# A change to a kernel

A Trainium2 kernel in raw Bass. Each change is traced through the code before it is run; then its result is given, and at the end why.

## The inputs

From the reference program:

~~~python
D_MODEL = 1024
BATCH = 1
SEQ = 1024
DEPTH = 2
GRID_W = 64
CTX_LEN = 256
HEAD_DIM = 64
A_HEADS = 8
A_KV_HEADS = 2
WINDOW = 128
A_BLOCK = 128
A_WIDTH = A_HEADS * HEAD_DIM
A_KV_WIDTH = A_KV_HEADS * HEAD_DIM
A_IN = A_WIDTH + 2 * A_KV_WIDTH
B_GROUPS = 8
B_WIDTH = 512
B_GROUP_DIM = B_WIDTH // B_GROUPS
CHUNK = 128
AB_IN = A_IN + 2 * B_WIDTH
AB_OUT = A_WIDTH + B_WIDTH
C_HEADS = 16
C_WIDTH = C_HEADS * HEAD_DIM
NA_ROWS = 8
NA_COLS = 16
NA_COL_BLOCK = 16
NA_KEY_COLS = 32
RPB_R = 2 * NA_ROWS - 1
RPB_C = 2 * NA_COLS - 1
D_FF = 4 * D_MODEL
ROPE_BASE = 10000.0
LN_EPS = 1e-5
NEG_INF = -1e30
DEEPNORM_ALPHA = (2 * DEPTH) ** 0.25
DEEPNORM_BETA = (8 * DEPTH) ** -0.25
N_EVEN = (DEPTH + 1) // 2
N_ODD = DEPTH // 2
kernel_name = 'hybrid_window_gmlp_natten_prefix_dit'
_drawn_inputs = setup_inputs
def setup_inputs(seed: int = 0) -> dict:
    key = jax.random.key(seed)
    ks = jax.random.split(key, 24)
    f32 = jnp.float32
    def nrm(k, shape, scale):
        return jax.random.normal(k, shape, f32) * scale
    return {
        'x': nrm(ks[0], (BATCH, SEQ, D_MODEL), 1.0),
        'c': nrm(ks[1], (BATCH, D_MODEL), 1.0),
        'ctx': nrm(ks[2], (BATCH, CTX_LEN, D_MODEL), 1.0),
        'c_ctx': nrm(ks[3], (D_MODEL,), 1.0),
        'w_mod': nrm(ks[4], (DEPTH, D_MODEL, 6 * D_MODEL), 0.5 * D_MODEL ** -0.5),
        'b_mod': nrm(ks[5], (DEPTH, 6 * D_MODEL), 0.02),
        'ab_w_in': nrm(ks[6], (N_EVEN, D_MODEL, AB_IN), D_MODEL ** -0.5),
        'a_sink': nrm(ks[7], (N_EVEN, A_HEADS), 1.0),
        'b_ln_g': 1.0 + nrm(ks[8], (N_EVEN, B_WIDTH), 0.02),
        'b_ln_b': nrm(ks[9], (N_EVEN, B_WIDTH), 0.02),
        'b_ws': nrm(ks[10], (N_EVEN, B_GROUPS, CHUNK, CHUNK), CHUNK ** -0.5),
        'b_bs': 1.0 + nrm(ks[11], (N_EVEN, B_GROUPS, CHUNK), 0.02),
        'ab_w_out': nrm(ks[12], (N_EVEN, AB_OUT, D_MODEL), DEEPNORM_BETA * AB_OUT ** -0.5),
        'c_w_in': nrm(ks[13], (N_ODD, D_MODEL, 3 * C_WIDTH), D_MODEL ** -0.5),
        'c_rpb': nrm(ks[14], (N_ODD, C_HEADS, RPB_R, RPB_C), 0.1),
        'c_w_out': nrm(ks[15], (N_ODD, C_WIDTH, D_MODEL), DEEPNORM_BETA * C_WIDTH ** -0.5),
        'ln1_g': 1.0 + nrm(ks[16], (DEPTH, D_MODEL), 0.02),
        'ln1_b': nrm(ks[17], (DEPTH, D_MODEL), 0.02),
        'mlp_w1': nrm(ks[18], (DEPTH, D_MODEL, D_FF), D_MODEL ** -0.5),
        'mlp_w2': nrm(ks[19], (DEPTH, D_FF, D_MODEL), DEEPNORM_BETA * D_FF ** -0.5),
        'ln2_g': 1.0 + nrm(ks[20], (DEPTH, D_MODEL), 0.02),
        'ln2_b': nrm(ks[21], (DEPTH, D_MODEL), 0.02),
    }
def setup_inputs(seed=0):
    import zlib
    import numpy as np
    out = dict(_drawn_inputs(seed))
    spreads = {}
    factors = {'ctx': 5.439,
     'b_mod': 3.33,
     'a_sink': 64.0,
     'b_ln_g': 61.98,
     'b_ln_b': 61.028,
     'b_bs': 62.104,
     'c_rpb': 64.0}
    for name, (base, spread) in spreads.items():
        noise = np.random.default_rng([zlib.crc32(name.encode()), seed]).standard_normal(out[name].shape)
        drawn = base * np.exp(spread * noise) if base else spread * noise
        out[name] = jnp.asarray(drawn.astype(out[name].dtype))
    for name, factor in factors.items():
        out[name] = (out[name] * factor).astype(out[name].dtype)
    return out
~~~

## The kernel

This version passes the check below. Parts that the changes do not touch are left out, as marked.

~~~python
import numpy as np
import concourse.bass as bass
from concourse import mybir
F32 = mybir.dt.float32
F32R = mybir.dt.float32r
ALU = mybir.AluOpType
ACT = mybir.ActivationFunctionType
AXX = mybir.AxisListType.X
P = 128
D = 1024
KT = D // P
SEQ, CTX = 1024, 256
TOK = SEQ + CTX
XT, CT = SEQ // P, CTX // P
DEPTH = 2
HD = 64
FF = 4 * D
FC = 256
NCH = FF // FC
# ... lines 20 to 26 left out
SH_A, SC_A, G_A, SH_M, SC_M, G_M = range(6)
# ... lines 28 to 68 left out
def stage_modulation(nc, io, k):
# ... lines 70 to 76 left out
    s_silu, s_tr, s_col, s_mm, s_add, s_turn, s_mod = [k.sem(f"mod_{x}") for x in ("silu", "tr", "col", "mm", "add", "turn", "mod")]
    s_part = [k.sem(f"mod_w{kt}") for kt in range(KT)]
    with nc.Block() as block:
        @block.sync
        def _(sp):
            sp.dma_start(crow[0:KT, :], io["c"].rearrange("a (k p) -> (a k) p", p=P)).then_inc(s_in, 16)
            sp.dma_start(crow[KT:2 * KT, :], io["c_ctx"].rearrange("(k p) -> k p", p=P)).then_inc(s_in, 16)
            for name, t in (("ident", k.ident), ("eps", k.eps)):
# ... lines 85 to 120 left out
        def _(dve):
# ... lines 122 to 126 left out
            dve.tensor_tensor(mrow[0:ROWS4, :], k.bank[1][0:ROWS4, :], brow[0:ROWS4, :], ALU.add).then_inc(s_add, 1)
            dve.wait_ge(s_turn, 1)
            for half in range(2):
                dst, src, plus = mod_columns(k, 0, half, k.bank[2])
                dve.tensor_scalar(dst, src, plus, None, ALU.add).then_inc(s_mod, 1)
# ... lines 132 to 136 left out
def mod_columns(k, batch, half, bank):
    layer, at = batch // 3, batch % 3 * 16 + 8 * half
    part = batch % 3 * 2 + half
    src = bank.rearrange("p (j q e) -> p q j e", q=QUAD, e=32)[:, 2 * half:2 * half + 2, :, 0:2]
# ... lines 141 to 144 left out
def stage_rows(nc, io, k, layer, kind):
    tag = f"r{layer}{kind}"
    sb = Place(nc, tag, k.after_ht)
    tiles = XT if (layer == DEPTH - 1 and kind) else XT + CT
# ... lines 149 to 153 left out
    if kind == 1:
        wh, wl = sb("wh", [P, KT, D], F32R), sb("wl", [P, KT, D], F32R)
        raw = sb("raw", [P, 2, D])
# ... lines 157 to 159 left out
    if kind < 2:
        xin = sb("xin", [P, xbuf, D])
    res = sb("res", [P, nbuf, D])
    modt = sb("modt", [P, mbuf, KT, P])
    if kind:
        lng, lnb = sb("lng", [P, D]), sb("lnb", [P, D])
    if kind == 2:
        rstd, nbias = sb("rstd", [P, 2, tiles]), sb("nbias", [P, tiles])
    if kind == 1:
        gate = sb("gate", [P, 2, D])
        stats, mv = sb("stats", [P, 2, 2, 6]), sb("mv", [P, 2, 2])
        rstd = sb("rstd", [P, 2, 2])
    if kind == 1:
        raww = nc.alloc_sbuf_tensor_at(f"{tag}_raww", [P, KT, D], F32, offset=shared)
        assert shared + KT * D * 4 <= sb.at
# ... lines 175 to 197 left out
    with nc.Block() as block:
        @block.sync
        def _(sp):
# ... lines 201 to 212 left out
            if kind:
                sp.dma_start(lng[:, :], bass.AP(tensor=io[f"ln{ln}_g"].tensor, offset=layer * D, ap=[[0, P], [1, D]])).then_inc(s_row, 16)
                sp.dma_start(lnb[:, :], bass.AP(tensor=io[f"ln{ln}_b"].tensor, offset=layer * D, ap=[[0, P], [1, D]])).then_inc(s_row, 16)
# ... lines 216 to 243 left out
        def _(pool):
            if kind:
                pool.wait_ge(s_row, 64 if kind == 1 else 32)
            for t in range(0, tiles, 2 if last else 1):
                if last:
                    pool.wait_ge(s_norm, t + 1)
                    pool.tensor_tensor(res[:, t % nbuf, :], res[:, t % nbuf, :], lng[:, :], ALU.mult).then_inc(s_g, 1)
                elif kind == 1:
                    r = res[:, t % nbuf, :]
                    pool.wait_ge(s_dve, C * t + 6)
                    pool.tensor_tensor(r, r, lng[:, :], ALU.mult).then_inc(s_g, 1)
                    pool.wait_ge(s_g, t + 1)
                    pool.tensor_tensor(r, r, lnb[:, :], ALU.add).then_inc(s_b, 1)
        @block.scalar
        def _(act):
# ... lines 259 to 263 left out
            def modulate(t):
# ... lines 265 to 267 left out
                for j in range(KT):
                    col = lambda part: k.mod[:, next_layer, part * KT + j, cond(t):cond(t) + 1]
                    a = act.activation(modt[:, t % mbuf, j, :], k.bank[4 + 2 * (t % 2) + j // 4][:, (j % 4) * P:(j % 4 + 1) * P], ACT.Identity,
                                       scale=col(msc), bias=col(msh))
# ... lines 272 to 283 left out
            if kind == 2:
                act.activation(rstd[:, 0, :], k.mv[:, 0:tiles, 1], ACT.Sqrt, bias=k.eps[:, 0:1]).then_inc(s_std, 1)
            for t in range(tiles):
                if kind == 1 and t + 1 < tiles:
                    high(t + 1)
                if last:
# ... lines 290 to 293 left out
                    act.activation(res[:, t % nbuf, :], y[:, t, :], ACT.Identity, scale=rstd[:, 1, t:t + 1],
                                   bias=nbias[:, t:t + 1]).then_inc(s_norm, 1)
                elif kind == 2:
                    modulate(t)
                elif kind == 1:
                    act.wait_ge(s_dve, C * t + 4)
                    act.activation(rstd[:, t % 2, 0:1], mv[:, t % 2, 1:2], ACT.Sqrt, bias=k.eps[:, 0:1]).then_inc(s_std, 1)
# ... lines 301 to 307 left out
        def _(dve):
            k.clear_last(dve)
            def low(t):
# ... lines 311 to 313 left out
                dve.tensor_tensor(catl[:, t % 2, :, :].rearrange("p j q -> p (j q)"), raw[:, t % 2, :],
                                  f32(cath[:, t % 2, :, :].rearrange("p j q -> p (j q)")), ALU.subtract).then_inc(s_low, 1)
            def split_ht(t):
# ... lines 317 to 320 left out
                for (lo, src_of), (hi, _) in zip(placed(k.htl, t), placed(k.hth, t)):
                    a = dve.tensor_tensor(lo, src_of(modt[:, t % mbuf, :, :]), f32(hi), ALU.subtract)
                a.then_inc(s_hl, 1)
            if kind == 1:
                low(0)
                for u in range(KT):
                    dve.wait_ge(s_whigh, u + 1)
                    dve.tensor_tensor(wl[:, u, :], raww[:, u, :], f32(wh[:, u, :]), ALU.subtract).then_inc(s_wlow, 1)
            if kind == 2:
# ... lines 330 to 333 left out
                if last:
                    dve.scalar_tensor_tensor(out=nbias[:, :], in0=k.mv[:, 0:tiles, 0], scalar=-1.0, in1=rstd[:, 1, :],
                                             op0=ALU.mult, op1=ALU.mult).then_inc(s_dve, 1)
                    for t in [t ^ 1 for t in range(tiles)]:
                        r = res[:, t % nbuf, :]
                        if t % 2:
                            dve.wait_ge(s_norm, t + 1)
                            dve.tensor_tensor(r, r, lng[:, :], ALU.mult).then_inc(s_odd, 1)
# ... lines 342 to 344 left out
                        dve.tensor_tensor(r, r, lnb[:, :], ALU.add).then_inc(s_b, 1)
                    return
                for t in range(tiles + 2):
                    if t < tiles:
# ... lines 349 to 352 left out
                        dve.scalar_tensor_tensor(out=r, in0=y[:, t, :], scalar=k.mv[:, t, 0:1], in1=lng[:, :],
                                                 op0=ALU.subtract, op1=ALU.mult).then_inc(s_dve, 1)
                        dve.wait_ge(s_dve, t + 2)
                        dve.scalar_tensor_tensor(out=r, in0=r, scalar=rstd[:, 1, t:t + 1], in1=lnb[:, :],
                                                 op0=ALU.mult, op1=ALU.add).then_inc(s_b, 1)
# ... lines 358 to 362 left out
            for t in range(tiles):
                if kind == 1 and t + 1 < tiles:
                    low(t + 1)
                if kind:
# ... lines 367 to 373 left out
                    for half in range(2):
                        i = dve.tensor_tensor(r[:, half * 512:half * 512 + 512], k.bank[b + half][:, :],
                                              g[:, half * 512:half * 512 + 512], ALU.mult)
# ... lines 377 to 379 left out
                    dve.scalar_tensor_tensor(out=r, in0=xin[:, t % xbuf, :], scalar=ALPHA, in1=r, op0=ALU.mult,
                                             op1=ALU.add).then_inc(s_dve, 1)
                    dve.wait_ge(s_dve, n + 2)
                    for half in range(2):
                        i = dve.bn_stats(stats[:, t % 2, half, :], r[:, half * 512:half * 512 + 512])
                    i.then_inc(s_dve, 1)
                    dve.wait_ge(s_dve, n + 3)
                    dve.bn_aggr(mv[:, t % 2, :], stats[:, t % 2, :, :].rearrange("p a b -> p (a b)")).then_inc(s_dve, 1)
# ... lines 388 to 392 left out
                    dve.tensor_scalar(r, r, mv[:, t % 2, 0:1], rstd[:, t % 2, 1:2], ALU.subtract, ALU.mult).then_inc(s_dve, 1)
# ... lines 394 to 399 left out
        def _(pe):
# ... lines 401 to 408 left out
            for t in range(tiles):
                if kind == 1:
                    if t >= 2:
                        pe.wait_ge(s_dve, C * (t - 2) + 1)
                    for kt in range(KT):
# ... lines 414 to 417 left out
                        for half in range(2):
                            n = slice(half * 512, half * 512 + 512)
                            o = k.bank[2 * (t % 2) + half][:, :]
# ... lines 421 to 432 left out
def stage_window(nc, io, k):
# ... lines 434 to 477 left out
    s_clear, s_brow, s_mm, s_add, s_turn, s_mod, s_gate = [sem(x) for x in ("clear", "brow", "mm", "add", "turn", "mod", "gate")]
# ... lines 479 to 482 left out
    SCORE_A, SCORE_B = k.pair[0], k.pair[1]
# ... lines 484 to 530 left out
    with nc.Block() as block:
# ... lines 532 to 649 left out
        def _(act):
# ... lines 651 to 669 left out
            def high(g):
# ... lines 671 to 682 left out
                else:
                    act.activation(qh[:, a:a + n], x, ACT.Copy, scale=HD ** -0.5).then_inc(s_hi, 1)
            def exps(n):
                keys = P * len(layout(unit(n)[1])[2]) + 1
                for hh in range(2):
                    act.wait_ge(s_max, 2 * n + hh + 1)
                    x, sm = sx[:, n % 2, hh, 0:keys], small[:, n % 2, hh, :]
                    act.activation(x, x, ACT.Exp, bias=sm[:, 0:1], scale=-1.0, accum_out=sm[:, 1:2]).then_inc(s_exp, 1)
# ... lines 691 to 743 left out
        def _(dve):
            k.clear_last(dve)
            def split(kind, it):
                dve.wait_ge(s_high[kind], it + 1)
                src, dst, h = raw[kind][:, :, :], wl[kind][:, :, :], f32(wh[kind][:, :, :])
                if kind == "v":
                    dve.tensor_tensor(dst, src, h, ALU.subtract).then_inc(s_low[kind], 1)
# ... lines 751 to 754 left out
                for e in range(2):
                    i = dve.tensor_tensor(dst[:, :, e, :], src[:, :, e, :], h[:, :, e, :], ALU.subtract)
                i.then_inc(s_low[kind], 1)
            def rotate(g):
# ... lines 759 to 765 left out
                dve.tensor_tensor(t1[:, 0:n], xq[:, 0:n], rc[:, a:a + n], ALU.mult).then_inc(s_rot, 1)
                for qd in range(4):
                    o, x = slice(32 * (qd ^ 1), 32 * (qd ^ 1) + 32), slice(32 * qd, 32 * qd + 32)
                    i = dve.tensor_tensor(t2[o, 0:n], xq[x, 0:n], rs[x, a:a + n], ALU.mult)
                i.then_inc(s_rot, 1)
                dve.wait_ge(s_rot, c + 2)
                dve.tensor_tensor(rot[:, 0:n], t1[:, 0:n], t2[:, 0:n], ALU.add).then_inc(s_rot, 1)
            def low(g):
# ... lines 774 to 780 left out
                if kind == "k":
                    dve.tensor_tensor(kl[:, a:a + n], x, f32(kh[:, a:a + n]), ALU.subtract).then_inc(s_lo, 1)
                else:
                    dve.scalar_tensor_tensor(out=ql[:, a:a + n], in0=x, scalar=HD ** -0.5, in1=f32(qh[:, a:a + n]),
                                             op0=ALU.mult, op1=ALU.subtract).then_inc(s_lo, 1)
# ... lines 786 to 789 left out
            def maxima(n):
# ... lines 791 to 798 left out
                for hh, two in enumerate((SCORE_A, SCORE_B)):
                    sm = small[:, n % 2, hh, :]
                    dve.tensor_tensor_reduce(sx[:, n % 2, hh, 0:keys], two[:, at:at + keys], table(hh, t), -1.0, 3.0e38,
                                             ALU.add, ALU.min, sm[:, 0:1]).then_inc(s_max, 1)
# ... lines 803 to 810 left out
            def normalise(n):
                keys = P * len(layout(unit(n)[1])[2])
                for hh in range(2):
# ... lines 814 to 817 left out
                    dve.tensor_scalar(x, x, sm[:, 2:3], None, ALU.mult).then_inc(s_p, 1)
            def mod_rows(b):
# ... lines 820 to 824 left out
                dve.tensor_tensor(mrow[0:ROWS4, :], BESIDE[0:ROWS4, :], brow[0:ROWS4, :], ALU.add).then_inc(s_add, 1)
            def mod_parts(b):
                dve.wait_ge(s_turn, b)
                for half in range(2):
                    dst, src, plus = mod_columns(k, b, half, BESIDE)
                    dve.tensor_scalar(dst, src, plus, None, ALU.add).then_inc(s_mod, 1)
# ... lines 831 to 844 left out
            for n in range(N + 1):
# ... lines 846 to 863 left out
                for u in gate_splits.get(n, ()):
                    dve.wait_ge(s_ghigh, u + 1)
                    dve.tensor_tensor(gwl[:, u % 4, :, :], graw[:, u % 2, :, :], f32(gwh[:, u % 4, :, :]), ALU.subtract).then_inc(s_glow, 1)
# ... lines 867 to 1010 left out
def stage_mix(nc, io, k):
    sb = Place(nc, "gate", k.after_ht)
    T = XT + CT
# ... lines 1014 to 1019 left out
    stats, mv, rstd = sb("stats", [P, 2, 6]), sb("mv", [P, T, 2]), sb("rstd", [P, 2, T])
# ... lines 1021 to 1027 left out
    with nc.Block() as block:
# ... lines 1029 to 1045 left out
        def _(act):
# ... lines 1047 to 1050 left out
            act.activation(rstd[:, 0, :], mv[:, :, 1], ACT.Sqrt, bias=k.eps[:, 0:1]).then_inc(s_std, 1)
# ... lines 1052 to 1060 left out
        def _(pool):
            pool.wait_ge(s_in, 64)
            for t in range(0, T, 2):
                x = vn[:, t, :]
                pool.wait_ge(s_dve, t // 2 * 3 + 2)
                pool.tensor_tensor(x, x, lng[:, :], ALU.mult).then_inc(s_ln, 1)
                pool.wait_ge(s_ln, t + 1)
                pool.tensor_tensor(x, x, lnb[:, :], ALU.add).then_inc(s_ln, 1)
        @block.vector
        def _(dve):
            k.clear_last(dve)
            for t in range(T):
                dve.wait_ge(s_gelu, t + 1)
                dve.bn_stats(stats[:, t % 2, :], gv[:, t, :]).then_inc(s_stat, 1)
                dve.wait_ge(s_stat, 2 * t + 1)
                dve.bn_aggr(mv[:, t, :], stats[:, t % 2, :]).then_inc(s_stat, 1)
                if t == 3:
                    dve.wait_ge(s_wst, 1)
                    for half in range(2):
                        dve.tensor_copy(wst[:, 4 * half:4 * half + 4, :], k.bank[4 + half][:, :].rearrange("p (g q) -> p g q", q=P)).then_inc(s_wsc, 1)
# ... lines 1081 to 1085 left out
            def combine(t):
# ... lines 1087 to 1091 left out
                for half in range(2):
                    dve.tensor_tensor(bo[:, t % 2, 256 * half:256 * (half + 1)].rearrange("p (g c) -> p g c", g=4),
                                      k.bank[2 * e + half][:, :].rearrange("p (g e c) -> p g e c", g=4, e=2)[:, :, t % 2, :],
                                      bst[:, 4 * half:4 * half + 4].unsqueeze(2).broadcast_to([P, 4, 64]), ALU.add).then_inc(s_bo, 1)
                dve.wait_ge(s_bo, B * t + 2)
                dve.wait_ge(s_gelu_u, t + 1)
                dve.tensor_tensor(bo[:, t % 2, :], bo[:, t % 2, :], uu[:, t, :], ALU.mult).then_inc(s_bo, 1)
            for t in range(0, T, 2):
                n = t // 2 * 3 + 1
                dve.tensor_scalar(vn[:, t, :], gv[:, t, :], mv[:, t, 0:1], rstd[:, 1, t:t + 1], ALU.subtract, ALU.mult).then_inc(s_dve, 1)
                dve.scalar_tensor_tensor(out=vn[:, t + 1, :], in0=gv[:, t + 1, :], scalar=mv[:, t + 1, 0:1], in1=lng[:, :],
                                         op0=ALU.subtract, op1=ALU.mult).then_inc(s_dve, 1)
                dve.wait_ge(s_dve, n + 2)
                dve.scalar_tensor_tensor(out=vn[:, t + 1, :], in0=vn[:, t + 1, :], scalar=rstd[:, 1, t + 1:t + 2], in1=lnb[:, :],
                                         op0=ALU.mult, op1=ALU.add).then_inc(s_dve, 1)
# ... lines 1107 to 1140 left out
def stage_attention(nc, io, k):
# ... lines 1142 to 1172 left out
    SCORE_A, SCORE_B = k.pair[0], k.pair[1]
# ... lines 1174 to 1213 left out
    with nc.Block() as block:
        @block.sync
        def _(sp):
            def weights(kind, it):
                if it:
                    sp.wait_ge(s_low[kind], it)
                col = "qkv".index(kind) * D + it * P
# ... lines 1221 to 1250 left out
        def _(pool):
# ... lines 1252 to 1256 left out
            for it in range(G):
# ... lines 1258 to 1261 left out
                for hh in range(2):
                    pool.tensor_tensor(tab[:, hh, W:W + 3 * P].rearrange("p (b r c) -> p b r c", b=3, c=BLK),
                                       skew[:, hh, :, 0:3 * BLK].rearrange("p r (b c) -> p b r c", b=3),
                                       rowm[:, :].rearrange("p (b r c) -> p b r c", b=3, c=BLK), ALU.add).then_inc(s_edge, 1)
# ... lines 1266 to 1268 left out
                for hh in range(2):
                    pool.tensor_tensor(tab[:, hh, 0:3 * P], tab[:, hh, W:W + 3 * P], colm[:, :], ALU.add).then_inc(s_mid, 1)
        @block.scalar
        def _(act):
# ... lines 1273 to 1277 left out
            def high(g):
# ... lines 1279 to 1285 left out
                else:
                    act.activation(qh[:, it % 2, a:a + n], x, ACT.Copy, scale=HD ** -0.5).then_inc(s_hi, 1)
            def exps(n):
                keys = P * len(layout(unit(n)[1])[2])
                for hh in range(2):
                    act.wait_ge(s_max, 2 * n + hh + 1)
                    x, sm = sx[:, n % 2, hh, 0:keys], small[:, n % 2, hh, :]
                    act.activation(x, x, ACT.Exp, bias=sm[:, 0:1], scale=-1.0, accum_out=sm[:, 1:2]).then_inc(s_exp, 1)
# ... lines 1294 to 1323 left out
        def _(dve):
            k.clear_last(dve)
            def split(kind, it):
                dve.wait_ge(s_high[kind], it + 1)
                dve.tensor_tensor(wl[kind][:, :, :], raw[kind][:, :, :], f32(wh[kind][:, :, :]), ALU.subtract).then_inc(s_low[kind], 1)
            def low(g):
# ... lines 1330 to 1334 left out
                if kind == "k":
                    dve.tensor_tensor(kl[:, it % KB, a:a + n], x, f32(kh[:, it % KB, a:a + n]), ALU.subtract).then_inc(s_lo, 1)
                else:
                    dve.scalar_tensor_tensor(out=ql[:, it % 2, a:a + n], in0=x, scalar=HD ** -0.5, in1=f32(qh[:, it % 2, a:a + n]),
                                             op0=ALU.mult, op1=ALU.subtract).then_inc(s_lo, 1)
# ... lines 1340 to 1343 left out
            def maxima(n):
# ... lines 1345 to 1354 left out
                for hh, two in enumerate((SCORE_A, SCORE_B)):
                    sm = small[:, n % 2, hh, :]
                    dve.tensor_tensor_reduce(sx[:, n % 2, hh, 0:keys], two[:, at:at + keys], table(hh, t), -1.0, 3.0e38,
                                             ALU.add, ALU.min, sm[:, 0:1]).then_inc(s_max, 1)
# ... lines 1359 to 1366 left out
            def normalise(n):
                keys = P * len(layout(unit(n)[1])[2])
                for hh in range(2):
# ... lines 1370 to 1373 left out
                    dve.tensor_scalar(x, x, sm[:, 2:3], None, ALU.mult).then_inc(s_p, 1)
# ... lines 1375 to 1500 left out
def stage_block(nc, io, k, layer):
    tiles = XT + CT if layer == 0 else XT
# ... lines 1503 to 1506 left out
    wh, wl = rb("wh", [P, KT, D], F32R), rb("wl", [P, KT, D], F32R)
    raw = rb("raw", [P, 2, D])
    cath, catl = rb("cath", [P, 2, KT, P], F32R), rb("catl", [P, 2, KT, P], F32R)
    shared = rb.at
    xres = rb("xin", [P, 1, D])
    res = rb("res", [P, 2, D])
    modt = rb("modt", [P, 1, KT, P])
    lng, lnb = rb("lng", [P, D]), rb("lnb", [P, D])
    rgate = rb("gate", [P, 2, D])
    rstats, rmv, rstd = rb("stats", [P, 2, 2, 6]), rb("mv", [P, 2, 2]), rb("rstd", [P, 2, 2])
    raww = nc.alloc_sbuf_tensor_at(f"{rtag}_raww", [P, KT, D], F32, offset=shared)
    assert shared + KT * D * 4 <= rb.at
# ... lines 1519 to 1522 left out
    s_dve, s_std, s_g, s_b, s_tr, s_mod, s_hh, s_hl, s_half = [rsem(x) for x in ("dve", "std", "g", "b", "tr", "mod", "hh", "hl", "half")]
# ... lines 1524 to 1527 left out
    NG, M = len(groups), FC // P
    J = NG * M
    NB1 = 3 if J % 3 == 0 else 4
# ... lines 1531 to 1533 left out
    wbh, wbl = sb("wbh", [P, M, D], F32R), sb("wbl", [P, M, D], F32R)
    rawa, rawb = sb("rawa", [P, M, KT, P]), sb("rawb", [P, M, D])
    ath, atl = sb("ath", [P, M, tiles * P], F32R), sb("atl", [P, M, tiles * P], F32R)
    rel, sq = sb("rel", [P, 2, 512]), sb("sq", [P, 2, 512])
    stats = sb("stats", [P, 2, 2, 6])
    final = layer == DEPTH - 1
    if final:
        growt, lng2, lnb2 = k.y[:, XT, :], k.y[:, XT + 1, :], sb("lnb2", [P, D])
        fmv, fstd = sb("fmv", [P, 2, 2]), sb("fstd", [P, 2, 2])
# ... lines 1543 to 1550 left out
    s_h, s_relu, s_sq, s_ath, s_atl, s_w2, s_y = [sem(x) for x in ("h", "relu", "sq", "ath", "atl", "w2", "y")]
    s_gate, s_x, s_gated, s_res, s_mom = sem("gate"), [sem("x0"), sem("x1")], sem("gated"), sem("res"), sem("mom")
    s_grow, s_lnrow, s_bg, s_fstd, s_fin = sem("grow"), sem("lnrow"), sem("bg"), sem("fstd"), sem("fin")
    s_yx, s_out, s_centre, s_frec = [sem(f"yx{t}") for t in range(XT)], [sem("out0"), sem("out1")], sem("centre"), sem("frec")
# ... lines 1555 to 1560 left out
    def over_steps(eng, body):
        body(0)
        with eng.Fori(1, NCH) as c:
            body(c)
    with nc.Block() as block:
        @block.sync
        def _(sp):
# ... lines 1568 to 1586 left out
            for t, name in ((lng, "ln1_g"), (lnb, "ln1_b")):
                sp.dma_start(t[:, :], bass.AP(tensor=io[name].tensor, offset=layer * D, ap=[[0, P], [1, D]])).then_inc(s_row, 16)
# ... lines 1589 to 1592 left out
            for t in range(tiles):
# ... lines 1594 to 1601 left out
                if final and t == tiles - 1:
# ... lines 1603 to 1610 left out
                    for x, name in ((lng2, "ln2_g"), (lnb2[:, :], "ln2_b")):
                        sp.dma_start(x, bass.AP(tensor=io[name].tensor, offset=layer * D, ap=[[0, P], [1, D]])).then_inc(s_lnrow, 16)
# ... lines 1613 to 1630 left out
            if final:
                for t in range(tiles):
                    sp.wait_ge(s_fin, t + 1)
                    sp.dma_start(rows(k.out[0], t, True), k.y[:, t, :]).then_inc(s_out[t % 2], 16)
                for i in range(2):
                    sp.wait_ge(s_out[i], 16 * (tiles // 2))
                return
            sp.wait_ge(s_alow, M * NCH)
            for i in range(2):
                sp.wait_ge(s_store[i], 16 * len(range(i, tiles, 2)))
            for t in range(tiles):
                if t == 2:
                    sp.wait_ge(s_blow, M * NCH)
                    for c in range(2):
                        sp.dma_start(gate[:, c, :].rearrange("p (j q) -> p j q", q=P),
                                     bass.AP(tensor=k.gate_dram.tensor, offset=((layer * 2 + 1) * 2 * KT + c) * P,
                                             ap=[[0, P], [2 * P, KT], [1, P]])).then_inc(s_gate, 16)
                if t >= 2:
                    sp.wait_ge(s_res, t - 1)
                sp.dma_start(xin[t % 2], rows(k.x_dram, t, layer == 1)).then_inc(s_x[t % 2], 16)
        @block.scalar
        def _(act):
            def high(t):
                act.wait_ge(s_raw[t % 2], 16 * (t // 2 + 1))
                if t >= 2:
                    act.wait_ge(s_yps, t - 1)
                act.activation(cat_of(cath, t), raw[:, t % 2, :], ACT.Copy).then_inc(s_high, 1)
            def modulate(t):
                act.wait_ge(s_tr, t + 1)
                if t:
                    act.wait_ge(s_hl, t)
                for j in range(KT):
                    col = lambda part: k.mod[:, layer, part * KT + j, cond(t):cond(t) + 1]
                    a = act.activation(modt[:, 0, j, :], k.bank[turn_bank(t) + j // 4][:, (j % 4) * P:(j % 4 + 1) * P], ACT.Identity,
                                       scale=col(SC_M), bias=col(SH_M))
                a.then_inc(s_mod, 1)
                act.wait_ge(s_mod, t + 1)
                act.activation(k.hth[:, :, t * P:(t + 1) * P], modt[:, 0, :, :], ACT.Copy).then_inc(s_hh, 1)
            def first_high():
                act.wait_ge(s_half, 1)
                for m in range(M):
                    act.wait_ge(s_first[m], 16)
                    act.activation(wah[:, m, :, :], raw_first[tiles % 2 ^ m], ACT.Copy).then_inc(s_ahigh, 1)
            high(0)
            for u in range(KT):
                act.wait_ge(s_raww[u], 16)
                act.activation(wh[:, u, :], raww[:, u, :], ACT.Copy).then_inc(s_whigh, 1)
            for t in range(tiles):
                if t + 1 < tiles:
                    high(t + 1)
                else:
                    first_high()
                act.wait_ge(s_dve, C * t + 4)
                act.activation(rstd[:, t % 2, 0:1], rmv[:, t % 2, 1:2], ACT.Sqrt, bias=k.eps[:, 0:1]).then_inc(s_std, 1)
                if t:
                    modulate(t - 1)
            modulate(tiles - 1)
            act.wait_ge(s_hl, tiles)
            act.wait_ge(s_b, tiles)
            for i in range(2):
                act.wait_ge(s_store[i], 16 * len(range(i, tiles, 2)))
            def step(c):
                for m in range(M):
                    if not starts(c):
                        wait(act, s_rawa[m], 16 * c)
                        wait(act, s_h, J * c)
                        act.activation(wah[:, m, :, :], rawa[:, m, :, :], ACT.Copy).then_inc(s_ahigh, 1)
                for g, (a, n) in enumerate(groups):
                    if g == NG - 1:
                        for m in range(M):
                            if final:
                                wait(act, s_bg, M * c + m + 1)
                            else:
                                wait(act, s_rawb[m], 16 * (c + 1))
                            wait(act, s_w2, tiles * c)
                            act.activation(wbh[:, m, :], rawb[:, m, :], ACT.Copy).then_inc(s_bhigh, 1)
                    for m in range(M):
                        j = J * c + g * M + m
                        jj = g * M + m
                        wait(act, s_h, j + 1)
                        wait(act, s_sq, j - 1)
                        wait(act, s_ath, j - 1)
                        act.activation(rel[:, m % 2, 0:n], k.bank[4 + jj % NB1][:, 0:n], ACT.Relu).then_inc(s_relu, 1)
                        wait(act, s_relu, j + 1)
# ... lines 1715 to 1723 stand in the diff
            for t in range(tiles):
                r = res[:, t % 2, :]
                pool.wait_ge(s_dve, C * t + 6)
                pool.tensor_tensor(r, r, lng[:, :], ALU.mult).then_inc(s_g, 1)
                pool.wait_ge(s_g, t + 1)
                pool.tensor_tensor(r, r, lnb[:, :], ALU.add).then_inc(s_b, 1)
            def step(c):
                for m in range(M):
                    if not starts(c):
                        wait(pool, s_ahigh, M * c + m + 1)
                        pool.tensor_tensor(wal[:, m, :, :], rawa[:, m, :, :], f32(wah[:, m, :, :]), ALU.subtract).then_inc(s_alow, 1)
                for g, (a, n) in enumerate(groups):
                    if final and g == NG - 1:
                        for m in range(M):
                            if starts(c):
                                pool.wait_ge(s_grow, 16)
                            wait(pool, s_rawb[m], 16 * (c + 1))
                            pool.tensor_tensor(rawb[:, m, :], rawb[:, m, :], growt, ALU.mult).then_inc(s_bg, 1)
                    for m in range(M):
                        j = J * c + g * M + m
                        wait(pool, s_relu, j + 1)
                        wait(pool, s_atl, j - 1)
                        r = rel[:, m % 2, 0:n]
                        pool.tensor_tensor(sq[:, m % 2, 0:n], r, r, ALU.mult).then_inc(s_sq, 1)
            over_steps(pool, step)
            if final:
                return
            pool.wait_ge(s_gate, 32)
            for t in range(tiles):
                pool.wait_ge(s_y, tiles * NCH + t + 1)
                pool.tensor_tensor(k.y[:, t, :], k.y[:, t, :], gate[:, cond(t), :], ALU.mult).then_inc(s_gated, 1)
        @block.vector
        def _(dve):
            k.clear_last(dve)
            def low(t):
                dve.wait_ge(s_high, t + 1)
                if t >= 2:
                    dve.wait_ge(s_yps, t - 1)
                dve.tensor_tensor(cat_of(catl, t), raw[:, t % 2, :], f32(cat_of(cath, t)), ALU.subtract).then_inc(s_low, 1)
            def split_ht(t):
                at = slice(t * P, (t + 1) * P)
                dve.wait_ge(s_hh, t + 1)
                dve.tensor_tensor(k.htl[:, :, at], modt[:, 0, :, :], f32(k.hth[:, :, at]), ALU.subtract).then_inc(s_hl, 1)
            def first_low():
                for m in range(M):
                    dve.wait_ge(s_ahigh, m + 1)
                    dve.tensor_tensor(wal[:, m, :, :], raw_first[tiles % 2 ^ m], f32(wah[:, m, :, :]), ALU.subtract).then_inc(s_alow, 1)
            def begin_y(first, end):
                for t in range(first, end):
                    if final:
                        dve.wait_ge(s_yx[t], 16)
                        dve.tensor_scalar(k.y[:, t, :], k.y[:, t, :], ALPHA, None, ALU.mult).then_inc(s_y, 1)
                    else:
                        dve.memset(k.y[:, t, :], 0.0).then_inc(s_y, 1)
            low(0)
            for u in range(KT):
                dve.wait_ge(s_whigh, u + 1)
                dve.tensor_tensor(wl[:, u, :], raww[:, u, :], f32(wh[:, u, :]), ALU.subtract).then_inc(s_wlow, 1)
            dve.wait_ge(s_row, 64)
            for t in range(tiles):
                if t + 1 < tiles:
                    low(t + 1)
                else:
                    first_low()
                n, r = C * t, res[:, t % 2, :]
                if t >= 2:
                    dve.wait_ge(s_store[t % 2], 16 * (t // 2))
                    dve.wait_ge(s_tr, t - 1)
                dve.wait_ge(s_yps, t + 1)
                for half in range(2):
                    cols = slice(half * 512, half * 512 + 512)
                    i = dve.tensor_tensor(r[:, cols], k.bank[2 * (t % 2) + half][:, :], rgate[:, cond(t), cols], ALU.mult)
                i.then_inc(s_dve, 1)
                dve.wait_ge(s_dve, n + 1)
                dve.wait_ge(s_xr, 16 * (t + 1))
                dve.scalar_tensor_tensor(out=r, in0=xres[:, 0, :], scalar=ALPHA, in1=r, op0=ALU.mult, op1=ALU.add).then_inc(s_dve, 1)
                dve.wait_ge(s_dve, n + 2)
                for half in range(2):
                    i = dve.bn_stats(rstats[:, t % 2, half, :], r[:, half * 512:half * 512 + 512])
                i.then_inc(s_dve, 1)
                dve.wait_ge(s_dve, n + 3)
                dve.bn_aggr(rmv[:, t % 2, :], rstats[:, t % 2, :, :].rearrange("p a b -> p (a b)")).then_inc(s_dve, 1)
                if t >= 2:
                    split_ht(t - 2)
                dve.wait_ge(s_std, t + 1)
                dve.reciprocal(rstd[:, t % 2, 1:2], rstd[:, t % 2, 0:1]).then_inc(s_dve, 1)
                dve.wait_ge(s_dve, n + 5)
                dve.tensor_scalar(r, r, rmv[:, t % 2, 0:1], rstd[:, t % 2, 1:2], ALU.subtract, ALU.mult).then_inc(s_dve, 1)
            begin_y(0, 0 if final else 2)
            split_ht(tiles - 2)
            begin_y(0 if final else 2, XT - 2 if final else XT)
            split_ht(tiles - 1)
            begin_y(XT - 2 if final else XT, tiles)
            def sum_tile(c, t):
                n = tiles * c + t
                wait(dve, s_w2, n + 1)
                wait(dve, s_y, n + 1)
                dve.tensor_tensor(k.y[:, t, :], k.y[:, t, :], k.pair[t % 2][:, :], ALU.add).then_inc(s_y, 1)
            def residual(t):
                y = k.y[:, t, :]
                dve.wait_ge(s_gated, t + 1)
                dve.wait_ge(s_x[t % 2], 16 * (t // 2 + 1))
                dve.scalar_tensor_tensor(out=y, in0=xin[t % 2], scalar=ALPHA, in1=y, op0=ALU.mult, op1=ALU.add).then_inc(s_res, 1)
                dve.wait_ge(s_res, t + 1)
                for half in range(2):
                    i = dve.bn_stats(stats[:, t % 2, half, :], k.y[:, t, half * 512:half * 512 + 512])
# ... lines 1830 to 1853 stand in the diff
                        for t in tiles_of(g):
                            sum_tile(c - 1, t)
                    if g == NG - 1:
                        for m in range(M):
                            wait(dve, s_bhigh, M * c + m + 1)
                            dve.tensor_tensor(wbl[:, m, :], rawb[:, m, :], f32(wbh[:, m, :]), ALU.subtract).then_inc(s_blow, 1)
                    for m in range(M):
                        j = J * c + g * M + m
                        wait(dve, s_sq, j + 1)
                        wait(dve, s_ath, j + 1)
                        dve.tensor_tensor(atl[:, m, a:a + n], sq[:, m % 2, 0:n], f32(ath[:, m, a:a + n]), ALU.subtract).then_inc(s_atl, 1)
            over_steps(dve, step)
            if final:
# ... lines 1867 to 1873 stand in the diff
            for t in range(tiles + 2):
                if t < tiles:
                    sum_tile(NCH - 1, t)
                if t >= 2:
                    residual(t - 2)
        @block.tensor
        def _(pe):
            def transposes(t):
                pe.wait_ge(s_b, t + 1)
                if t >= 2:
                    pe.wait_ge(s_mod, t - 1)
                for j in range(KT):
                    i = pe.transpose(k.bank[turn_bank(t) + j // 4][:, (j % 4) * P:(j % 4 + 1) * P], res[:, t % 2, j * P:(j + 1) * P], k.ident[:, :])
                i.then_inc(s_tr, 1)
            for t in range(tiles):
                if t >= 2:
                    pe.wait_ge(s_dve, C * (t - 2) + 1)
                for kt in range(KT):
                    if t == 0:
                        pe.wait_ge(s_wlow, kt + 1)
                    if kt == 0:
                        pe.wait_ge(s_low, t + 1)
                    for half in range(2):
                        n = slice(half * 512, half * 512 + 512)
                        o = k.bank[2 * (t % 2) + half][:, :]
                        pe.matmul(o, cath[:, t % 2, kt, :], wh[:, kt, n], start=kt == 0, stop=False)
                        pe.matmul(o, cath[:, t % 2, kt, :], wl[:, kt, n], start=False, stop=False)
                        i = pe.matmul(o, catl[:, t % 2, kt, :], wh[:, kt, n], start=False, stop=kt == KT - 1)
                    if t == tiles - 1 and kt == 3:
                        i.then_inc(s_half, 1)
                i.then_inc(s_yps, 1)
                if t:
                    transposes(t - 1)
            def second(c, g):
                for t in tiles_of(g):
                    n = tiles * c + t
                    wait(pe, s_y, tiles + n - 1)
                    wait(pe, s_atl, J * c + M * (g + 1))
                    wait(pe, s_blow, M * (c + 1))
                    ts = slice(t * P, t * P + P)
                    for half in range(2):
                        o, cols = k.bank[2 * (t % 2) + half][:, :], slice(half * 512, half * 512 + 512)
                        for m in range(M):
                            pe.matmul(o, ath[:, m, ts], wbh[:, m, cols], start=m == 0, stop=False)
                            pe.matmul(o, ath[:, m, ts], wbl[:, m, cols], start=False, stop=False)
                            i = pe.matmul(o, atl[:, m, ts], wbh[:, m, cols], start=False, stop=m == M - 1)
                    i.then_inc(s_w2, 1)
            def step(c):
                for g, (a, n) in enumerate(groups):
                    if starts(c):
                        if g == 0:
                            pe.wait_ge(s_mod, tiles - 2)
                        if g == 1:
                            transposes(tiles - 1)
                        pe.wait_ge(s_hl, tiles_of(g)[-1] + 1)
                    else:
                        second(c - 1, g)
                    for m in range(M):
                        jj = g * M + m
                        wait(pe, s_alow, M * c + m + 1)
                        wait(pe, s_relu, J * c + jj + 1 - NB1)
                        o = k.bank[4 + jj % NB1][:, 0:n]
                        for kt in range(KT):
                            xh, xl = k.hth[:, kt, a:a + n], k.htl[:, kt, a:a + n]
                            pe.matmul(o, wah[:, m, kt, :], xh, start=kt == 0, stop=False)
                            pe.matmul(o, wah[:, m, kt, :], xl, start=False, stop=False)
                            i = pe.matmul(o, wal[:, m, kt, :], xh, start=False, stop=kt == KT - 1)
                        i.then_inc(s_h, 1)
            over_steps(pe, step)
            for g in range(NG):
                second(NCH - 1, g)
def constants():
    out = {"ident": np.eye(P, dtype=np.float32)}
    tok = np.arange(SEQ)
    n_pairs = HD // 4
    freqs = (np.float32(10000.0) ** (-np.arange(n_pairs, dtype=np.float32) / n_pairs)).astype(np.float32)
    row, col = (tok // GRID_W).astype(np.float32), (tok % GRID_W).astype(np.float32)
    ang = np.concatenate([row[:, None] * freqs, col[:, None] * freqs], axis=-1).astype(np.float32)
    cos, sin = np.cos(ang).T, np.sin(ang).T
    out["rope_c"] = np.ascontiguousarray(np.tile(cos, (4, 1))).astype(np.float32)
# ... lines 1954 to 1963 left out
    out["eps"] = np.full((P, 1), EPS, np.float32)
    return out
def build(nc, io, out):
# ... lines 1967 to 1970 left out
    for name, shape in (("ident", [P, P]), ("eps", [P, 1]), ("mod", [P, 2, 48, 2]), ("ccol", [P, 2 * KT])):
# ... lines 1972 to 1974 left out
    k.ident, k.eps, k.mod, k.ccol = (small[x] for x in ("ident", "eps", "mod", "ccol"))
# ... lines 1976 to 1979 left out
    k.y = nc.alloc_sbuf_tensor_at("y", [P, XT + CT, D], F32, offset=k.y_at)
    k.mv = nc.alloc_sbuf_tensor_at("moments", [P, XT + CT, 2], F32, offset=k.y_at + (XT + CT) * D * 4)
    k.after_y = k.y_at + (XT + CT) * D * 4 + 96
    assert (XT + CT) * 2 * 4 <= 96
    pairs = [nc.alloc_psum_tensor(f"pair{i}", [P, 1024], F32) for i in range(4)]
    k.pair = pairs
    k.bank = [pairs[i // 2][:, (i % 2) * 512:(i % 2) * 512 + 512] for i in range(8)]
    k.x_dram = nc.dram_tensor("x_rows", [TOK, D], F32, kind="Internal").ap()
    k.cat_dram = nc.dram_tensor("cat_cols", [D, TOK], F32, kind="Internal").ap()
# ... lines 1989 to 1999 left out
def kernel(**inputs):
# ... lines 2001 to 2010 left out
    out = nc.dram_tensor("out_x", (1, SEQ, D), F32, kind="ExternalOutput").ap()
# ... lines 2012 to 2014 left out
~~~

## The check

Each version is built for the chip and then run in the instruction-level simulator with its race detector on. The run must end, and the outputs must be finite and agree with the reference within bounds. A version can fail by a data race, a semaphore race, a deadlock, NaN or inf, wrong values, a read of memory that it has not written, or a refusal by the build. The simulator fills memory that was never written with NaN and refuses most reads of bytes that still belong to an earlier tile.

## Change 1, to the kernel above

~~~diff
--- before.py
+++ after.py
@@ -1715,9 +1715,13 @@
                         act.activation(ath[:, m, a:a + n], rel[:, m % 2, 0:n], ACT.Square).then_inc(s_ath, 1)
             over_steps(act, step)
             if final:
+                act.wait_ge(s_sq, J * NCH)
                 for t in range(tiles):
                     act.wait_ge(s_mom, 2 * t + 2)
-                    act.activation(fstd[:, t % 2, 0:1], fmv[:, t % 2, 1:2], ACT.Sqrt, bias=k.eps[:, 0:1]).then_inc(s_fstd, 1)
+                    act.activation(rel[:, :, :].rearrange("p a b -> p (a b)"), k.y[:, t, :], ACT.Square, bias=fmv[:, t % 2, 0:1],
+                                   accum_out=fmv[:, t % 2, 1:2]).then_inc(s_centre, 1)
+                    act.wait_ge(s_centre, t + 1)
+                    act.activation(fstd[:, t % 2, 0:1], fmv[:, t % 2, 1:2], ACT.Sqrt, bias=k.eps[:, 0:1], scale=1.0 / D).then_inc(s_fstd, 1)
         @block.gpsimd
         def _(pool):
             pool.wait_ge(s_row, 64)
@@ -1830,24 +1834,25 @@
                 i.then_inc(s_mom, 1)
                 dve.wait_ge(s_mom, 2 * t + 1)
                 dve.bn_aggr(k.mv[:, t, :], stats[:, t % 2, :, :].rearrange("p a b -> p (a b)")).then_inc(s_mom, 1)
-            def moments_bn(t):
-                sum_tile(NCH - 1, t)
-                dve.wait_ge(s_y, tiles * NCH + t + 1)
-                for half in range(2):
-                    i = dve.bn_stats(stats[:, t % 2, half, :], k.y[:, t, half * 512:half * 512 + 512])
-                i.then_inc(s_mom, 1)
+            def moments_sum(t):
+                n = tiles * (NCH - 1) + t
+                dve.wait_ge(s_w2, n + 1)
+                dve.wait_ge(s_y, n + 1)
+                if t >= 2:
+                    dve.wait_ge(s_fstd, t - 1)
+                dve.tensor_tensor_reduce(k.y[:, t, :], k.y[:, t, :], k.pair[t % 2][:, :], 1.0, 0.0,
+                                         ALU.add, ALU.add, stats[:, t % 2, 0, 0:1]).then_inc(s_mom, 1)
                 dve.wait_ge(s_mom, 2 * t + 1)
-                dve.bn_aggr(fmv[:, t % 2, :], stats[:, t % 2, :, :].rearrange("p a b -> p (a b)")).then_inc(s_mom, 1)
-                dve.wait_ge(s_mom, 2 * t + 2)
-                dve.scalar_tensor_tensor(out=k.y[:, t, :], in0=k.y[:, t, :], scalar=fmv[:, t % 2, 0:1], in1=lng2,
-                                         op0=ALU.subtract, op1=ALU.mult).then_inc(s_res, 1)
+                dve.tensor_scalar(fmv[:, t % 2, 0:1], stats[:, t % 2, 0, 0:1], -1.0 / D, None, ALU.mult).then_inc(s_mom, 1)
             def finish(t):
+                y = k.y[:, t, :]
+                dve.wait_ge(s_centre, t + 1)
+                dve.scalar_tensor_tensor(out=y, in0=y, scalar=fmv[:, t % 2, 0:1], in1=lng2, op0=ALU.add, op1=ALU.mult).then_inc(s_res, 1)
                 dve.wait_ge(s_fstd, t + 1)
                 dve.reciprocal(fstd[:, t % 2, 1:2], fstd[:, t % 2, 0:1]).then_inc(s_frec, 1)
                 dve.wait_ge(s_frec, t + 1)
                 dve.wait_ge(s_res, t + 1)
-                dve.scalar_tensor_tensor(out=k.y[:, t, :], in0=k.y[:, t, :], scalar=fstd[:, t % 2, 1:2], in1=lnb2[:, :],
-                                         op0=ALU.mult, op1=ALU.add).then_inc(s_fin, 1)
+                dve.scalar_tensor_tensor(out=y, in0=y, scalar=fstd[:, t % 2, 1:2], in1=lnb2[:, :], op0=ALU.mult, op1=ALU.add).then_inc(s_fin, 1)
             def step(c):
                 for g, (a, n) in enumerate(groups):
                     if not starts(c):
@@ -1867,7 +1872,7 @@
                 dve.wait_ge(s_lnrow, 32)
                 for t in range(tiles + 1):
                     if t < tiles:
-                        moments_bn(t)
+                        moments_sum(t)
                     if t:
                         finish(t - 1)
                 return
~~~

### Trace

1. The hunks in order.
- ACT, after `over_steps(act, step)` in the final layer: one new wait `s_sq >= J * NCH`. Per tile, a Square of `k.y[:, t, :]` goes into all of `rel` (scratch, 2 x 512 floats) with bias `fmv[:, t % 2, 0:1]` and accumulator `fmv[:, t % 2, 1:2]`, incrementing `s_centre`. A wait on `s_centre` follows, then the Sqrt with scale 1/D.
- DVE: `moments_bn` is removed with its `sum_tile`, its wait on `s_y`, and the bn_stats, bn_aggr and centring ops. `moments_sum` replaces it: waits on `s_w2`, `s_y`, `s_fstd`, a fused add and sum into `k.y` and `stats`, and a scaled negative mean into `fmv`. It increments `s_mom` twice.
- DVE `finish`: waits `s_centre`, centres and multiplies by `lng2` (increments `s_res`), then reciprocal and last op as before.
- The final loop calls `moments_sum`.

2. Numbers for the final layer. `layer == DEPTH - 1`, so `tiles` = XT = 8. NCH = 4096/256 = 16 and M = 2. The scratch `rel` is 512 columns wide; its groups of up to 512 columns cover 4 tiles each if tokens are cut evenly. The definition of `groups` is left out, but nothing below depends on the exact cut.

3. ACT's overwrite of `rel`. Earlier readers are Pool's `sq` products and ACT's own Squares into `ath`. Pool's last product increments `s_sq` to J*16, which the new wait covers. Is ACT's own last read complete? ACT's next wait is `s_mom >= 2`. DVE posts that only after its last step, which passed `wait(dve, s_ath, j + 1)` with j = J*16 - 1. So every `ath` Square has completed before `rel` is rewritten. From tile to tile, `act.wait_ge(s_centre, t + 1)` orders the two writes of `rel`.

4. The fused op's operands. `tensor_tensor_reduce` takes an SBUF input `k.y[:, t, :]` and a PSUM input `k.pair[t % 2][:, :]`. That is one PSUM tensor input, which the Trainium skill's PSUM page allows for VectorE. The same call form stands in `maxima`. By that argument order, scale 1.0 and initial value 0.0 with add and add give y + pair and its sum. The product with -1/1024 is the negative mean, and Square with it as bias gives (y - mean)^2. Sqrt with scale 1/D plus eps matches the variance, so the arithmetic agrees.

5. Reuse of the small buffers, t = 0, 1, 2. At t = 2 slot 0 of `stats` and `fmv` is rewritten.
- DVE waits `s_fstd >= 1`, posted by ACT's Sqrt of tile 0. ACT had waited `s_mom >= 2` and `s_centre >= 1`, so the tensor_scalar that read `stats` and the Square that read `fmv` are both done.
- The DVE read of `fmv[:, 0, 0:1]` in `finish(0)` ran in trip t = 1 and was followed by `dve.wait_ge(s_res, 1)`.
- At t = 7 the wait is `s_fstd >= 6`, from tile 5, the same slot's previous user.

6. Reads of y. ACT reads `k.y[:, t, :]` after `s_mom >= 2t + 2`; the fused op's increment is 2t + 1, and DVE waited on it. The centring write in `finish` follows `s_centre >= t + 1`, hence after the Square has read. The second write in `finish` waits on `s_res` and `s_frec`. The output DMA waits on `s_fin`, posted by the last op as before. No pair is left unordered here.

7. What went out with `moments_bn`. It called `sum_tile(NCH - 1, t)`, which ends in `.then_inc(s_y, 1)`. `moments_sum` carries the add into `k.y`, but its increment goes to `s_mom`. Its own wait is `s_y >= 8*15 + t + 1`, from 121 to 128. Does anyone else need the increments above 128?

8. Count `s_y` in the new version. `begin_y` gives 8 in total over its three calls. The DVE step for c = 1 to 15 runs `sum_tile(c - 1, t)` for 8 tiles, giving 120. The total is 128. The other printed places that touch `s_y` in the final layer do not raise it: Pool returns before its `s_y` wait, and ACT has none.

9. PE's consumer. After its loop PE runs `second(NCH - 1, g)`, where `n = tiles * c + t` and `wait(pe, s_y, tiles + n - 1)`. With c = 15:
- t = 0: n = 120, needs 127. Met.
- t = 1: n = 121, needs 128. Met.
- t = 2: n = 122, needs 129. Available at most 128.
- t = 7: needs 134.
In the old version the value 129 came from the last-pass `sum_tile` of tile 0, which frees `k.pair[0]` for tile 2. That source is gone.

10. Follow DVE. Trip t = 0 waits `s_w2 >= 121`, met by PE's tile 0. Trip t = 1 waits 122, met, and then `finish(0)` completes with ACT's help. Trip t = 2 waits `s_w2 >= 123`, which PE posts only after its tile 2 matmuls. PE is stopped at `s_y >= 129`. DVE holds no instruction that could raise `s_y`, and ACT stops at `s_mom >= 6`. SP completes two output tiles at most and then waits on `s_fin`. Every engine is blocked.

11. Could the helper `wait` soften this? Its body is left out. In PE's last pass it is called with plain counts, and the old counts fit exactly: tile n needs the sum of tile n - 2, at value 8 + (n - 2) + 1. It would have to drop a wait that protects `k.pair` for the stop not to occur, and then PE's tile 2 would overwrite a bank pair with nothing ordering it after DVE's read. The printed lines show an ordinary wait.

12. Weighing. The rewrite of the layer-norm arithmetic and its buffer reuse hold in steps 3 to 6. The one fault is the lost `s_y` increment, which is met on every schedule at the third tile of the last down-projection pass, in the final layer. No race or bad value comes ahead of it in tiles 0 and 1. The forecast is that PE waits for 129 on a semaphore that ends at 128 while DVE waits for PE: a deadlock.

Verdict before the run: it deadlocks (chance of passing: 3 in 100).

### Result

The version deadlocked.

~~~text
DeadlockException: Deadlock detected!
simulate(): machine quiescent with 18 timeline(s) still parked — deadlock:
  The program has branches, so an instruction said to be still to come may never run.
  Core 0: PE is stuck at I-16655 (EventSemaphore, just before kernel.py:1922): m1_y (Sem254) is 128 and must be >= 129. Everyt
~~~

## Trying a fix

Steps 7 to 10 found it: `m1_y` is `s_y`, at 128, and PE's 129 is tile 2's wait in `second`; the message is cut after "Everyt". The fused add must post `s_y` again; an earlier post would free `k.pair[0]` too soon.

~~~diff
--- before.py
+++ after.py
@@ -1718,5 +1718,5 @@
                 act.wait_ge(s_sq, J * NCH)
                 for t in range(tiles):
-                    act.wait_ge(s_mom, 2 * t + 2)
+                    act.wait_ge(s_mom, t + 1)
                     act.activation(rel[:, :, :].rearrange("p a b -> p (a b)"), k.y[:, t, :], ACT.Square, bias=fmv[:, t % 2, 0:1],
                                    accum_out=fmv[:, t % 2, 1:2]).then_inc(s_centre, 1)
@@ -1842,6 +1842,6 @@
                     dve.wait_ge(s_fstd, t - 1)
                 dve.tensor_tensor_reduce(k.y[:, t, :], k.y[:, t, :], k.pair[t % 2][:, :], 1.0, 0.0,
-                                         ALU.add, ALU.add, stats[:, t % 2, 0, 0:1]).then_inc(s_mom, 1)
-                dve.wait_ge(s_mom, 2 * t + 1)
+                                         ALU.add, ALU.add, stats[:, t % 2, 0, 0:1]).then_inc(s_y, 1)
+                dve.wait_ge(s_y, tiles * NCH + t + 1)
                 dve.tensor_scalar(fmv[:, t % 2, 0:1], stats[:, t % 2, 0, 0:1], -1.0 / D, None, ALU.mult).then_inc(s_mom, 1)
             def finish(t):
~~~

The fused add of tile t raises `s_y` to 129 + t, so tile 2 gets 129 and tile 7 its 134. DVE waits for that same count before reading `stats`. `s_mom` now rises once per tile, and ACT's wait follows it as t + 1. The remaining risk is a fault hidden past tile 2, in slot reuse or in the sums; steps 3 to 6 found that order and arithmetic sound, so a pass is likely. Chance of passing: 90 in 100.

The patched version passed the check.

The run confirms that PE's last pass gets its counts and that the rewritten norm, with its reuse of `rel`, `stats` and `fmv`, agrees with the reference; the patched version was not run on a chip. The patch cures the fault and gives up no part of the change. "must post" is too strong: the `tensor_scalar` after the wait could post `s_y` too, with the other waits matched. The hunks were not tested alone.

## Why change 1 failed

The deciding rule is in the code: a wait for a value above the sum of all increments never ends. In the kernel that passed, `sum_tile(NCH - 1, t)` inside `moments_bn` posted `s_y` once per tile, and that told PE that `k.pair[t % 2]` had been read. A chip's semaphore would stay at 128 too, so it would hang; that is not run.

The trace in hindsight. The trace's forecast was right, and steps 8 to 10 decided it. Step 10 says "Every engine is blocked": Pool's body has already ended by `if final: return`, as step 8 says, and whether Pool waits after that is not printed; PE, DVE, ACT and SP wait inside their bodies. Step 2 guesses the cut of `groups`, whose lines are left out, and nothing rests on it. Step 11 ends by saying that the printed lines show an ordinary wait, but the body of the helper `wait` is left out and only its calls are printed; the message shows PE stopped at 129, which settles it. Step 4 inferred the argument order of the fused reduction; the patched version uses the same arguments and gives values within the bounds.

To carry over. When a change takes out code that posted a semaphore, such as a helper that a fused instruction replaces, total that semaphore's increments again and compare the sum with the largest value that any engine waits for, in the final pass above all.
